# A change to a kernel

A Trainium2 kernel in Tile. Each change is traced through the code before it is run; then its result is given, and at the end why.

## The inputs

From the reference program:

~~~python
D_MODEL = 2048
BATCH = 1
SEQ = 512
DEPTH = 1
HEAD_DIM = 64
RWKV_WIDTH = 3 * D_MODEL // 8
POOL_WIDTH = D_MODEL // 4
SB_WIDTH = D_MODEL - RWKV_WIDTH - POOL_WIDTH
D_MIX = RWKV_WIDTH + POOL_WIDTH + SB_WIDTH
RWKV_HEADS = RWKV_WIDTH // HEAD_DIM
SB_HEADS = SB_WIDTH // HEAD_DIM
DECAY_RANK = 64
ICLR_RANK = 64
POOL_WINDOWS = (2, 4, 8, 16)
POOL_GROUPS = len(POOL_WINDOWS)
POOL_GROUP_WIDTH = POOL_WIDTH // POOL_GROUPS
SB_BLOCK = 128
RMS_EPS = 1e-6
GN_EPS = 64e-5
A_COLS = 4 * RWKV_WIDTH + DECAY_RANK + ICLR_RANK
B_COLS = 2 * POOL_WIDTH
C_COLS = 4 * SB_WIDTH
IN_COLS = A_COLS + B_COLS + C_COLS
kernel_name = "hymba_rwkv7_pool_stickbreak"
_first_inputs = setup_inputs
_narrow_inputs = setup_inputs
~~~

The reference program's inputs, by name, type and shape:

~~~text
x: float32 [1, 512, 2048]
norm_g: float32 [1, 2048]
w_in: float32 [1, 2048, 7296]
mu_a: float32 [1, 3200]
w_up: float32 [1, 64, 768]
w0: float32 [1, 768]
a_up: float32 [1, 64, 768]
a0: float32 [1, 768]
k_k: float32 [1, 768]
k_a: float32 [1, 768]
r_k: float32 [1, 12, 64]
gn_g: float32 [1, 768]
gn_b: float32 [1, 768]
pool_w: float32 [1, 4, 128, 128]
pool_scale: float32 [1, 512]
qn_g: float32 [1, 64]
kn_g: float32 [1, 64]
w_out: float32 [1, 2048, 2048]
~~~

## The kernel

This version passes the check below.

~~~python
import math
from contextlib import ExitStack
import concourse.bass as bass
import concourse.tile as tile
from concourse import mybir
from concourse._compat import with_exitstack
F32 = mybir.dt.float32
F32R = mybir.dt.float32r
AF = mybir.ActivationFunctionType
ALU = mybir.AluOpType
P = 128
D = 2048
T = 512
HD = 64
C = 64
NC_ = T // C
KT = D // P
NPAIR = 6
NPOOL = 4
WINDOWS = (2, 4, 8, 16)
RMS_EPS = 1e-6
GN_EPS = 64e-5
V_G = 0
V_MU = 16
V_W0 = 41
V_A0 = 47
V_KK = 53
V_KA = 59
V_RK = 65
V_GNG = 71
V_GNB = 77
V_PS = 83
V_QN = 87
V_KN = 88
NV = 89
K_ID = 0
K_ONE = 128
K_STRICT = 256
K_INCL = 320
K_ICNT = 384
K_UNIT = 448
NK = 449
NFIRST = 3
BANKS = {"pj": 2, "g": 3, "c": 2, "y": 1}
MARGIN = 1.5
TIGHT = 0.05
AHEAD = 300
EVACUATE = 25
DL = 4.0
def tile_order():
    tiles = [("wdad", 0)]
    for p in range(NPAIR):
        tiles += [("k", p), ("r", p), ("v", p), ("ga", p)]
        tiles += [("cq", p), ("ck", p), ("cv", p), ("cg", p)]
    for g in range(NPOOL):
        tiles += [("pu", g), ("pg", g)]
    return tiles
def tile_column(kind, i):
    rw, dec, pool = 768, 64, 512
    a_cols = 4 * rw + 2 * dec
    base = {
        "r": 0, "k": rw, "v": 2 * rw, "ga": 3 * rw, "wdad": 4 * rw,
        "pu": a_cols, "pg": a_cols + pool,
        "cq": a_cols + 2 * pool, "ck": a_cols + 2 * pool + rw,
        "cv": a_cols + 2 * pool + 2 * rw, "cg": a_cols + 2 * pool + 3 * rw,
    }[kind]
    return base + i * P
TILES = tile_order()
TILE_INDEX = {t: n for n, t in enumerate(TILES)}
MU_TILES = [t for t in TILES if t[0] in ("wdad", "k", "r", "v", "ga")]
MU_INDEX = {t: n for n, t in enumerate(MU_TILES)}
Y_TILE = {("a", i): i for i in range(6)} | {("b", i): 6 + i for i in range(4)} | {("c", i): 10 + i for i in range(6)}
class Pace:
    def __init__(self):
        self.now = 0.0
        self.ready = {}
        self.read = {}
        self.busy = {"dve": [], "act": [], "pool": []}
        self.slots = {}
        self.queue = 0.0
    @staticmethod
    def key(a):
        return a.tensor.name if hasattr(a, "tensor") else a.name
    @staticmethod
    def free(a):
        n = 1
        for e in a.shape[1:]:
            n *= e
        return n
    def place(self, eng, at, cost):
        q = self.busy[eng]
        i, t = 0, at
        for i, (b, e) in enumerate(q):
            if e <= t:
                continue
            if t + cost <= b:
                q.insert(i, (t, t + cost))
                break
            t = e
        else:
            q.append((t, t + cost))
        del q[:-80]
        return t + cost
    def cost(self, eng, f, out, ins):
        n = self.free(out)
        if eng == "act":
            return 0.2 + n * 0.00083
        if eng == "pool":
            if f in ("memset", "affine_select"):
                return 0.2 + n * 0.0015
            return 0.1 + n * 0.0031
        if f == "tensor_tensor_scan":
            n *= 2
        if f in ("tensor_scalar", "memset"):
            n *= 0.5
        return 0.165 + n * 0.00104
    read_psum = frozenset()
    def record(self, eng, f, out, ins):
        at = self.now
        for a in ins:
            at = max(at, self.ready.get(self.key(a), 0.0))
        end = self.place(eng, at, self.cost(eng, f, out, ins))
        self.ready[self.key(out)] = end + 0.12
        for a in ins:
            k = self.key(a)
            self.read[k] = max(self.read.get(k, 0.0), end)
    def matmul(self, out, lhsT, rhs):
        n = self.free(rhs)
        m = self.free(lhsT)
        if rhs.dtype == F32R:
            c = max(n / 2400.0 + 0.010, 0.19 * m / 128)
        else:
            c = max(4 * max(n, 64) / 2400.0, 0.214 if m > 64 else 0.1) * (0.6 if m <= 64 or rhs.shape[0] <= 64 else 1.0)
        self.now += c + 0.004
        self.ready[self.key(out)] = self.now + 0.28
    def transfer(self, out, src):
        at = max(self.now, self.ready.get(self.key(src), 0.0))
        if at < self.now + 1.0:
            at = self.queue = max(at, self.queue) + 0.45
        self.ready[self.key(out)] = at + DL
    def bank(self, tag, bufs, nm):
        q = self.slots.setdefault(tag, [])
        if len(q) >= bufs:
            q.remove(min(q, key=lambda k: self.read.get(k, 1e9)))
        q.append(nm)
    def bank_at(self, tag, bufs):
        q = self.slots.get(tag, [])
        if len(q) < bufs:
            return 0.0
        return min(self.read.get(k, 1e9) for k in q)
class Timed:
    def __init__(self, engine, eng, pace):
        self.engine, self.eng, self.pace = engine, eng, pace
    def __getattr__(self, f):
        call = getattr(self.engine, f)
        if f == "preload_act_table_set":
            return call
        def issue(*args, **kw):
            aps = [a for a in list(args) + list(kw.values()) if hasattr(a, "shape")]
            out = kw["out"] if "out" in kw else args[0]
            ins = [a for a in aps if a is not out]
            if f != "memset":
                self.pace.record(self.eng, f, out, ins)
            return call(*args, **kw)
        return issue
@with_exitstack
def hybrid_trunk_kernel(ctx: ExitStack, tc: tile.TileContext, x, xT, w_in, w_out, vecs, consts, up_w, pool_w, out, tap=None):
    nc = tc.nc
    pace = Pace()
    pe = nc.tensor
    dve, act, pool = Timed(nc.vector, "dve", pace), Timed(nc.scalar, "act", pace), Timed(nc.gpsimd, "pool", pace)
    def dma(out, in_, queue=nc.sync):
        pace.transfer(out, in_)
        queue.dma_start(out=out, in_=in_)
    cp = ctx.enter_context(tc.tile_pool(name="cp", bufs=1))
    hp = ctx.enter_context(tc.tile_pool(name="hp", bufs=1))
    wp = ctx.enter_context(tc.tile_pool(name="wp", bufs=2))
    yp = ctx.enter_context(tc.tile_pool(name="yp", bufs=1))
    rp = ctx.enter_context(tc.tile_pool(name="rp", bufs=1))
    ap = ctx.enter_context(tc.tile_pool(name="ap", bufs=1))
    tp = ctx.enter_context(tc.tile_pool(name="tp", bufs=13))
    dr = ctx.enter_context(tc.tile_pool(name="dr", bufs=2, space=bass.MemoryType.DRAM))
    ps = ctx.enter_context(tc.tile_pool(name="ps", bufs=1, space=bass.MemoryType.PSUM))
    uid = [0]
    def name(s):
        uid[0] += 1
        return f"{s}_{uid[0]}"
    TW = T + 16
    def tmpr(s="tr"):
        return tp.tile([P, TW], F32R, tag="t", name=name(s))[:, 0:T]
    def tmp(s="t", cols=T):
        return tp.tile([P, TW], F32, tag="t", name=name(s))[:, 0:cols]
    def bank(tag, s):
        t = ps.tile([P, 512], F32, tag=tag, bufs=BANKS[tag], name=name(s))
        pace.bank(tag, BANKS[tag], Pace.key(t))
        return t
    def pj():
        return bank("pj", "pj")
    def gb(s="g"):
        return bank("g", s)
    def cb(s="c"):
        return bank("c", s)
    vec = cp.tile([P, NV], F32, name="vec")
    dma(out=vec, in_=vecs)
    kon = cp.tile([P, NK], F32, name="kon")
    ident = kon[:, K_ID:K_ID + P]
    bone = kon[:, K_ONE:K_ONE + P]
    strict = kon[:, K_STRICT:K_STRICT + C]
    incl = kon[:, K_INCL:K_INCL + C]
    unit = kon[:, K_UNIT:K_UNIT + 1]
    ones_c = cp.tile([P, P], F32, name="ones_c")
    dve.memset(ones_c, 1.0)
    bone_r = cp.tile([P, P], F32R, name="bone_r")
    bmean_r = cp.tile([P, P], F32R, name="bmean_r")
    biases = cp.tile([P, 4], F32, name="biases")
    for i, b in enumerate((RMS_EPS, GN_EPS, -0.5, 0.0)):
        dve.memset(biases[:, i:i + 1], b)
    eps_rms, eps_gn, neg_half = biases[:, 0:1], biases[:, 1:2], biases[:, 2:3]
    nvec = cp.tile([P, 14], F32, name="nvec")
    def load_constants():
        dma(out=kon, in_=consts)
        dve.tensor_copy(out=bone_r, in_=bone)
        dve.tensor_scalar(bmean_r, bone, 1.0 / HD, None, ALU.mult)
        dve.tensor_scalar(nvec[:, 0:12], vec[:, V_W0:V_W0 + 12], -1.0, None, ALU.mult)
        dve.tensor_scalar(nvec[:, 12:13], vec[:, V_QN:V_QN + 1], HD ** -0.5, None, ALU.mult)
    amr_flat = rp.tile([P, NC_ * 4 * C], F32, tag="amr", name="amr")
    amr = amr_flat.rearrange("p (c a t) -> p c a t", c=NC_, a=4)
    lt = rp.tile([P, NC_, 2, C], F32, tag="lt", name="lt")
    hh = [hp.tile([P, T], F32R, tag=f"hh{k}", name=f"hh{k}") for k in range(KT)]
    hl = [hp.tile([P, T], F32R, tag=f"hl{k}", name=f"hl{k}") for k in range(KT)]
    rstd = cp.tile([P, T], F32, name="rstd")
    xsum = cp.tile([P, 2, 4], F32, name="xsum")
    warm = ps.tile([P, 512], F32, tag="pj", bufs=BANKS["pj"], name="warm")
    for _ in range(11):
        pe.matmul(warm[:, 0:P], ones_c, ones_c, start=True, stop=True)
    xk = []
    raw0 = {}
    KQ = 4
    for pl, tag, parts in ((ap, "q2", 1), (ap, "k2", 1), (ap, "w30", 1), (rp, "bk", 2), (rp, "bkt", 2), (rp, "rx", 2),
                           (rp, "uv", 2), (None, "amr", 3), (ap, "w20", 1), (ap, "w21", 1)):
        if pl is None:
            xt = amr_flat[:, 0:parts * T].rearrange("p (k t) -> p k t", k=parts)
        else:
            xt = pl.tile([P, parts, T], F32, tag=tag, name=name("x"))
        k = len(xk)
        dma(out=xt, in_=xT[k:k + parts].rearrange("k p t -> p k t"))
        xk += [xt[:, i, :] for i in range(parts)]
        for n in range(NFIRST if len(xk) > 2 else 1):
            j = n if len(xk) > 2 else len(xk) - 1
            kq = 0 if len(xk) < 4 else (len(xk) - 1) // KQ
            if (kq, j) not in raw0:
                raw0[kq, j] = tmp("fr")
                dma(out=raw0[kq, j], in_=w_in[j, :, kq * KQ * P:(kq + 1) * KQ * P])
    def load_h(k):
        g = vec[:, V_G + k:V_G + k + 1]
        act.activation(hh[k], xk[k], AF.Copy, scale=g)
        dve.scalar_tensor_tensor(hl[k], xk[k], g, hh[k].bitcast(F32), ALU.mult, ALU.subtract)
    def row_sums():
        for i in range(8):
            xs = yp.tile([P, D // 2], F32, tag="y12" if i % 2 == 0 else "y14", name=name("xs"))
            dma(out=xs, in_=x[(i // 2) * P:(i // 2 + 1) * P, (i % 2) * (D // 2):(i % 2 + 1) * (D // 2)])
            act.activation(xs, xs, AF.Square, accum_out=xsum[:, i % 2, i // 2:i // 2 + 1])
    def newton_rsqrt(ms, eps, bias, t=None):
        y0 = tmp("y0")
        act.activation(y0, ms, AF.Ln, bias=bias)
        act.activation(y0, y0, AF.Exp, scale=-0.5)
        t = tmp("nt") if t is None else t
        dve.tensor_tensor(t, y0, y0, ALU.mult)
        dve.scalar_tensor_tensor(t, ms, eps, t, ALU.add, ALU.mult)
        dve.tensor_scalar(t, t, -0.5, 1.5, ALU.mult, ALU.add)
        return y0, t
    def emit_rstd():
        rt = cp.tile([P, 3, 4], F32, name="rt")
        ms, y0, t = rt[:, 0, :], rt[:, 1, :], rt[:, 2, :]
        dve.tensor_tensor(ms, xsum[:, 0, :], xsum[:, 1, :], ALU.add)
        dve.tensor_scalar(ms, ms, 1.0 / D, RMS_EPS, ALU.mult, ALU.add)
        act.activation(y0, ms, AF.Ln)
        act.activation(y0, y0, AF.Exp, scale=-0.5)
        dve.tensor_tensor(t, y0, y0, ALU.mult)
        dve.tensor_tensor(t, ms, t, ALU.mult)
        dve.tensor_scalar(t, t, -0.5, 1.5, ALU.mult, ALU.add)
        dve.tensor_tensor(y0, y0, t, ALU.mult)
        dg = tmp("dg")
        for i in range(4):
            dve.tensor_scalar(dg[:, i * P:(i + 1) * P], ident, y0[:, i:i + 1], None, ALU.mult)
        rb = gb("rb")
        pe.matmul(rb, ones_c, dg, start=True, stop=True)
        dve.tensor_copy(out=rstd, in_=rb)
    tasks = []
    def mm(o, lhsT, rhs, start=True, stop=True):
        pe.matmul(o, lhsT, rhs, start=start, stop=stop)
        pace.matmul(o, lhsT, rhs)
    def transpose(o, src):
        pe.transpose(o, src, ident)
        pace.now += 0.11
        pace.ready[Pace.key(o)] = pace.now + 0.28
    def need(*tiles, tag=None, margin=MARGIN):
        def at():
            t = max([pace.ready.get(Pace.key(a), 0.0) for a in tiles] + [0.0])
            return margin + (max(t, pace.bank_at(tag, BANKS[tag])) if tag else t)
        return at
    def soon(*tiles):
        return need(*tiles, margin=-1.5)
    def spawn(gen):
        tasks.append([gen, lambda: 0.0])
    def pump(force=False):
        for t in list(tasks):
            while t in tasks and (force or t[1]() <= pace.now):
                try:
                    t[1] = next(t[0])
                except StopIteration:
                    tasks.remove(t)
                    break
                if t[1] is None:
                    t[1] = lambda: 0.0
                    break
    got = {}
    def split(src):
        h = tmpr("sh")[:, 0:src.shape[-1]]
        l = tmpr("sl")[:, 0:src.shape[-1]]
        act.copy(out=h, in_=src)
        dve.tensor_tensor(l, src, h.bitcast(F32), ALU.subtract)
        return h, l
    def block_sum(o, blocks, parts):
        mm(o, blocks, parts[0], True, False)
        mm(o, blocks, parts[1], False, True)
    HK = KT // 2
    def split_weights(src):
        raw = wp.tile([P, HK * P], F32, tag="raw", bufs=2, name=name("raw"))
        dma(out=raw, in_=src)
        wh = wp.tile([P, HK * P], F32R, tag="wh", name=name("wh"))
        wl = wp.tile([P, HK * P], F32R, tag="wl", name=name("wl"))
        act.copy(out=wh, in_=raw)
        dve.tensor_tensor(wl, raw, wh.bitcast(F32), ALU.subtract)
        return wh, wl
    def three(out_ps, ah, al, bh, bl, first, last):
        mm(out_ps, ah, bh, first, False)
        pump()
        mm(out_ps, ah, bl, False, False)
        pump()
        mm(out_ps, al, bh, False, last)
        pump()
    stream = []
    for n in range(NFIRST, len(TILES)):
        for half in range(2):
            stream.append(w_in[n, :, half * HK * P:(half + 1) * HK * P])
    first_out = len(stream)
    for n in range(4):
        for kk in range(KT // 2):
            stream.append(w_out[n, kk])
    fetched = {}
    def fetch(i):
        if i < len(stream) and i not in fetched:
            with tc.high_priority(offset=AHEAD if i > 1 else 60):
                fetched[i] = split_weights(stream[i])
    def weights(i):
        fetch(i)
        fetch(i + 1)
        return fetched.pop(i)
    def project(n):
        o = pj()
        for half in range(2):
            wh, wl = weights(2 * (n - NFIRST) + half)
            for j in range(HK):
                k = half * HK + j
                sl = slice(j * P, (j + 1) * P)
                three(o, wh[:, sl], wl[:, sl], hh[k], hl[k], k == 0, k == KT - 1)
        return o
    def scaled(o):
        u = tmp("u")
        with tc.high_priority(offset=EVACUATE):
            dve.tensor_tensor(u, o, rstd, ALU.mult)
        return u
    def shifted(o, n, dst=None):
        mu = vec[:, V_MU + MU_INDEX[TILES[n]]:V_MU + MU_INDEX[TILES[n]] + 1]
        u = tmp("u", T + 1)
        pool.memset(u[:, 0:1], 0.0)
        with tc.high_priority(offset=EVACUATE):
            dve.tensor_tensor(u[:, 1:], o, rstd, ALU.mult)
        d = tmp("d")
        pool.tensor_tensor(d, u[:, :T], u[:, 1:], ALU.subtract)
        s = dst if dst is not None else d
        dve.scalar_tensor_tensor(s, d, mu, u[:, 1:], ALU.mult, ALU.add)
        return s
    def sigmoid(src, bias=None, post=None):
        e = tmp("e")
        if bias is None:
            act.activation(e, src, AF.Exp, scale=-1.0)
        else:
            act.activation(e, src, AF.Exp, scale=-1.0, bias=bias)
        pool.tensor_scalar(e, e, 1e18, None, ALU.min)
        act.activation(e, e, AF.Ln, bias=1.0)
        if post is None:
            act.activation(e, e, AF.Exp, scale=-1.0)
        else:
            act.activation(e, e, AF.Exp, scale=-1.0, bias=post)
        return e
    yt = {}
    ypair = {}
    def ytile(branch, i):
        n = Y_TILE[(branch, i)]
        if n >= 12:
            if n - n % 2 not in ypair:
                ypair[n - n % 2] = yp.tile([P, 2 * T], F32, tag=f"y{n - n % 2}", name=f"y{n - n % 2}")
            yt[n] = ypair[n - n % 2][:, n % 2 * T:(n % 2 + 1) * T]
            return yt[n]
        yt[n] = yp.tile([P, T], F32, tag=f"y{n}", name=f"y{n}")
        return yt[n]
    def scratch(slot, s):
        return yp.tile([P, T], F32, tag=f"y{6 + slot}", name=name(s))
    def silu_into(dst, src):
        s = sigmoid(src)
        pool.tensor_tensor(dst, src, s, ALU.mult)
    wd2 = cp.tile([P, T], F32R, name="wd2")
    ad2 = cp.tile([P, T], F32R, name="ad2")
    lo, hi = slice(0, HD), slice(HD, P)
    quad = ((0, lo, hi), (1, hi, lo))
    B = 32
    def rwkv(p):
        col = lambda v: vec[:, v + p:v + p + 1]
        while ("k", p) not in got or (p > 0 and not done.get(("mid", p - 1))):
            yield None
        ks = got.pop(("k", p))
        up = tmp("up", 2 * P)
        dma(out=up, in_=up_w[p])
        uph, upl = split(up)
        sq = tmp("sq")
        act.activation(sq, ks, AF.Square, scale=col(V_KK))
        sqp = split(sq)
        yield need(uph, upl, wd2, tag="g")
        dec = gb("dec")
        mm(dec, uph[:, 0:P], wd2, True, False)
        mm(dec, upl[:, 0:P], wd2, False, True)
        lam = sigmoid(dec, bias=nvec[:, p:p + 1], post=neg_half)
        yield need(ad2, tag="g")
        av = gb("av")
        mm(av, uph[:, P:2 * P], ad2, True, False)
        mm(av, upl[:, P:2 * P], ad2, False, True)
        a = sigmoid(av, bias=nvec[:, 6 + p:7 + p])
        yield need(*sqp, tag="g")
        ss = gb("ss")
        block_sum(ss, bone_r, sqp)
        rn = sq
        dve.tensor_scalar(rn, ss, 1e-24, None, ALU.max)
        act.activation(rn, rn, AF.Ln)
        act.activation(rn, rn, AF.Exp, scale=-0.5)
        c = tmp("c")
        for j in range(NC_):
            cj = slice(j * C, (j + 1) * C)
            dve.tensor_tensor_scan(c[:, cj], unit.to_broadcast([P, C]), lam[:, cj], 0.0, ALU.mult, ALU.add)
        e = tmp("E", NC_ * (C + 1)).rearrange("p (c t) -> p c t", c=NC_)
        pool.memset(e[:, :, 0:1], 1.0)
        c3 = c.rearrange("p (c t) -> p c t", t=C)
        act.activation(e[:, :, 1:], c3, AF.Exp, scale=-1.0)
        ei = lam
        act.activation(ei, c, AF.Exp)
        ei3 = ei.rearrange("p (c t) -> p c t", t=C)
        ec = rp.tile([P, NC_], F32, tag="ec", name=name("ec"))
        pool.tensor_copy(out=ec, in_=e[:, :, C])
        yield soon(rn)
        kkn = rn
        dve.scalar_tensor_tensor(kkn, ks, col(V_KK), rn, ALU.mult, ALU.mult)
        kk3 = kkn.rearrange("p (c t) -> p c t", t=C)
        ba = c
        dve.tensor_tensor(ba, kkn, a, ALU.mult)
        ba3 = ba.rearrange("p (c t) -> p c t", t=C)
        kp = a
        dve.tensor_scalar(a, a, 1.0, col(V_KA), ALU.subtract, ALU.mult)
        dve.scalar_tensor_tensor(kp, a, 1.0, ks, ALU.add, ALU.mult)
        kp3 = kp.rearrange("p (c t) -> p c t", t=C)
        while p > 0 and not done.get(("rwkv", p - 1)):
            yield None
        bk = rp.tile([P, NC_, 2, C], F32, tag="bk", name=name("bk"))
        for h, s, other in quad:
            pool.memset(amr[other, :, h, :], 0.0)
            dve.scalar_tensor_tensor(bk[s, :, h, :], ba3[s], -1.0, ei3[s], ALU.mult, ALU.mult)
            dve.tensor_tensor(bk[s, :, 1 - h, :], kp3[s], ei3[s], ALU.mult)
            dve.tensor_tensor(amr[s, :, h, :], kk3[s], e[s, :, 0:C], ALU.mult)
        while ("r", p) not in got:
            yield None
        rs = got.pop(("r", p))
        r3 = rs.rearrange("p (c t) -> p c t", t=C)
        dve.tensor_tensor(amr[lo, :, 2, :], r3[lo], e[lo, :, 1:], ALU.mult)
        pool.tensor_tensor(amr[hi, :, 3, :], r3[hi], e[hi, :, 1:], ALU.mult)
        m1 = tmp("m1")
        dve.scalar_tensor_tensor(m1, rs, col(V_RK), kp, ALU.mult, ALU.mult)
        yield soon(rs)
        bkt = rp.tile([P, NC_, P], F32, tag="bkt", name=name("bkt"))
        rx = rp.tile([P, NC_, 2, C], F32, tag="rx", name=name("rx"))
        ms = strict.rearrange("p (o t) -> p o t", o=1)
        mi = incl.rearrange("p (o t) -> p o t", o=1)
        for half in range(2):
            cs = slice(4 * half, 4 * half + 4)
            for h, s, other in quad:
                yield need(*([amr_flat, bk] if half == 0 and h == 0 else []), tag="g")
                g = gb("gm")
                for j in range(4):
                    cc = 4 * half + j
                    mm(g[:, j * P:(j + 1) * P], bk[:, cc, :, :], amr[:, cc, h:4:2, :])
                g4 = g.rearrange("p (c a t) -> p c a t", c=4, a=2)
                dve.tensor_tensor(lt[s, cs, h, :], g4[s, :, 0, :], ms[s].to_broadcast([HD, 4, C]), ALU.mult)
                dve.tensor_tensor(amr[other, cs, h, :], g4[other, :, 0, :], ms[other].to_broadcast([HD, 4, C]), ALU.mult)
                dve.tensor_tensor(rx[:, cs, h, :], g4[:, :, 1, :], mi.to_broadcast([P, 4, C]), ALU.mult)
        s1 = dr.tile([32, B, B], F32, tag="s1", name=name("s1"))
        s2 = dr.tile([32, B, B], F32, tag="s2", name=name("s2"))
        s1v = s1.rearrange("(c h b) s t -> s c h b t", h=2, b=2)
        s2v = s2.rearrange("(c h b) s t -> s c h b t", h=2, b=2)
        for h in range(2):
            for b in range(2):
                r0 = h * HD + b * B
                dma(out=s1v[:, :, h, b, :], in_=lt[r0:r0 + B, :, h, b * B:(b + 1) * B])
        for half in range(2):
            yield need(bk, tag="g")
            tr = gb("tr")
            for j in range(4):
                transpose(tr[:, j * P:(j + 1) * P], bk[:, 4 * half + j, :, :])
            act.copy(out=bkt[:, 4 * half:4 * half + 4, :], in_=tr.rearrange("p (c t) -> p c t", c=4))
        nblk = rp.tile([P, B, B], F32, tag="bk", name=name("nblk"))
        xblk = tmp("xblk", 8 * B).rearrange("p (i t) -> p i t", t=B)
        s1r = s1.rearrange("k (i g) t -> g k i t", g=4)
        s2r = s2.rearrange("k (i g) t -> g k i t", g=4)
        for r in range(4):
            dma(out=nblk[r * B:(r + 1) * B], in_=s1)
        dma(out=xblk, in_=s1r)
        yield soon(xblk)
        pr = tmp("pr")
        for j in range(1, B - 1):
            m = B - 1 - j
            ni = (j + 3) // 4
            prv = pr[:, :ni * m].rearrange("p (s t) -> p s t", t=m)
            dve.tensor_tensor(prv, xblk[:, 0:ni, j:j + 1].to_broadcast([P, ni, m]),
                              nblk[:, j:j + 1, j + 1:B].to_broadcast([P, ni, m]), ALU.mult)
            dve.tensor_tensor(xblk[:, 0:ni, j + 1:B], xblk[:, 0:ni, j + 1:B], prv, ALU.add)
            if j % 6 == 0:
                yield soon(xblk)
        for r in range(4):
            dve.memset(xblk.rearrange("p i t -> p (i t)")[r * B:(r + 1) * B, r:8 * B:B + 4], 1.0)
        dma(out=s2r, in_=xblk)
        for h in range(2):
            for b in range(2):
                r0 = h * HD + b * B
                dma(out=lt[r0:r0 + B, :, h, b * B:(b + 1) * B], in_=s2v[:, :, h, b, :])
        while ("v", p) not in got:
            yield None
        vs = got.pop(("v", p))
        m1p = split(m1)
        yield need(*m1p, tag="g")
        bn = gb("bn")
        block_sum(bn, bone_r, m1p)
        bv = scratch(0, "bv")
        dve.tensor_tensor(bv, bn, vs, ALU.mult)
        uv = rp.tile([P, NC_, 2, C], F32, tag="uv", name=name("uv"))
        yield need(vs, tag="g")
        vt = gb("vt")
        for j in range(4):
            transpose(vt[:, j * P:(j + 1) * P], vs[:, j * P:(j + 1) * P])
        vt4 = vt.rearrange("p (c h v) -> p c h v", c=4, h=2)
        for h, dst in ((0, hi), (1, lo)):
            for par, src in ((0, lo), (1, hi)):
                dve.tensor_copy(out=uv[dst, par::2, h, :], in_=vt4[src, :, h, :])
        yield soon(lt)
        xt = tmp("xt", NC_ * B)
        xt3 = xt.rearrange("p (c t) -> p c t", t=B)
        for h in range(2):
            dve.transpose(xt3[h * HD:h * HD + B], lt[h * HD:h * HD + B, :, h, 0:B])
        yield need(xt, tag="g")
        q1 = gb("q1")
        w1 = tmp("w1", NC_ * B)
        for cc in range(NC_):
            for h in range(2):
                r0 = h * HD
                mm(q1[r0 + B:r0 + 2 * B, cc * B:(cc + 1) * B], lt[r0:r0 + B, cc, h, B:C], xt3[r0:r0 + B, cc, :])
        for h in range(2):
            r0 = h * HD + B
            dve.tensor_copy(out=w1[r0:r0 + B, :], in_=q1[r0:r0 + B, :NC_ * B])
        yield need(w1, tag="g")
        q2 = gb("q2")
        for cc in range(NC_):
            for h in range(2):
                r0 = h * HD
                mm(q2[r0:r0 + B, cc * B:(cc + 1) * B], w1[r0 + B:r0 + C, cc * B:(cc + 1) * B], lt[r0 + B:r0 + C, cc, h, B:C])
        for h in range(2):
            r0 = h * HD
            dve.tensor_copy(out=lt[r0:r0 + B, :, h, B:C], in_=q2[r0:r0 + B, :NC_ * B].rearrange("p (c t) -> p c t", t=B))
        done[("mid", p)] = True
        y = scratch(1, "yc")
        for h, s, o in quad:
            pool.memset(uv[s, 0, h, :], 0.0)
        for cc in range(NC_):
            last = cc + 1 == NC_
            yield need(amr_flat, uv, tag="c", margin=TIGHT)
            wus = cb("wus")
            wps, ups, sps = wus[:, 0:P], wus[:, P:P + C], wus[:, 2 * P:3 * P]
            mm(wps, amr[:, cc, 0:2, :], uv[:, cc, :, :])
            wsb = rp.tile([P, C], F32, tag="wsb", bufs=2, name=name("wsb"))
            dve.tensor_copy(out=wsb[lo, :], in_=wps[lo, 0:C])
            dve.tensor_copy(out=wsb[hi, :], in_=wps[hi, C:P])
            if not last:
                se = rp.tile([P, C], F32, tag="se", bufs=2, name=name("se"))
                for h, s, o in quad:
                    pool.tensor_scalar(se[s, :], uv[s, cc, h, :], ec[s, cc:cc + 1], None, ALU.mult)
            yield need(wsb, lt, tag="y" if cc % 4 == 0 else None, margin=TIGHT)
            mm(ups, lt[:, cc, :, :], wsb)
            if cc % 4 == 0:
                ybank = bank("y", "y")
            yps = ybank[:, (cc % 4) * P:(cc % 4 + 1) * P]
            mm(yps, uv[:, cc, :, :], amr[:, cc, 2:4, :], True, False)
            dve.tensor_copy(out=uv[lo, cc, 0, :], in_=ups[lo, :])
            dve.tensor_copy(out=uv[hi, cc, 1, :], in_=ups[hi, :])
            yield need(uv, margin=TIGHT + 0.1)
            if not last:
                mm(sps, bkt[:, cc, :], uv[:, cc, :, :])
                for h, s, o in quad:
                    dve.scalar_tensor_tensor(uv[s, cc + 1, h, :], sps[s, h * C:(h + 1) * C], ec[s, cc:cc + 1], se[s, :], ALU.mult, ALU.add)
            mm(yps, uv[:, cc, :, :], rx[:, cc, :, :], False, True)
            if cc % 4 == 3:
                y4 = ybank.rearrange("p (c h t) -> p c h t", c=4, h=2)
                yo = y[:, (cc - 3) * C:(cc + 1) * C].rearrange("p (c t) -> p c t", t=C)
                for h, s, o in quad:
                    act.copy(out=yo[s], in_=y4[s, :, h, :])
        done[("rwkv", p)] = True
        yp2 = split(y)
        yield need(*yp2, tag="g")
        mu = gb("mu")
        block_sum(mu, bmean_r, yp2)
        dve.tensor_tensor(y, y, mu, ALU.subtract)
        sq = tmp("sq")
        act.activation(sq, y, AF.Square)
        sqp = split(sq)
        yield need(*sqp, tag="g")
        var = gb("var")
        block_sum(var, bmean_r, sqp)
        act.activation(sq, var, AF.Ln, bias=eps_gn)
        act.activation(sq, sq, AF.Exp, scale=-0.5)
        dve.scalar_tensor_tensor(y, y, col(V_GNG), sq, ALU.mult, ALU.mult)
        dve.scalar_tensor_tensor(y, y, col(V_GNB), bv, ALU.add, ALU.add)
        gate = yt[Y_TILE[("a", p)]]
        dve.tensor_tensor(gate, y, gate, ALU.mult)
        done[("gn", p)] = True
    def attention(p):
        qk = []
        for kind, gain, slot in (("cq", nvec[:, 12:13], 2), ("ck", vec[:, V_KN:V_KN + 1], 3)):
            while (kind, p) not in got:
                yield None
            raw = got.pop((kind, p))
            dst = scratch(slot, kind)
            sq = tmp("qs")
            act.activation(sq, raw, AF.Square)
            sqp = split(sq)
            yield need(*sqp, tag="g")
            ms = gb("qm")
            block_sum(ms, bmean_r, sqp)
            y0, t = newton_rsqrt(ms, RMS_EPS, eps_rms, sq)
            dve.scalar_tensor_tensor(raw, raw, gain, y0, ALU.mult, ALU.mult)
            dve.tensor_tensor(dst, raw, t, ALU.mult)
            qk.append(dst)
        q, k = qk
        yield need(q, k)
        kr = tmpr("kr")
        act.copy(out=kr, in_=k)
        klo = tmpr("klo")
        dve.tensor_tensor(klo, k, kr.bitcast(F32), ALU.subtract)
        head = []
        for h in range(2):
            s = slice(h * HD, (h + 1) * HD)
            other = hi if h == 0 else lo
            q2 = ap.tile([P, T], F32R, tag="q2", name=name("q2"))
            k2 = ap.tile([P, T], F32R, tag="k2", name=name("k2"))
            act.copy(out=q2[s, :], in_=q[s, :])
            dve.tensor_tensor(q2[other, :], q[s, :], q2[s, :].bitcast(F32), ALU.subtract)
            dve.tensor_copy(out=k2[s, :], in_=kr[s, :])
            act.copy(out=k2[other, :], in_=k[s, :])
            kl2 = ap.tile([P, T], F32R, tag="kl2", name=name("kl2"))
            pool.tensor_copy(out=kl2[s, :], in_=klo[s, :])
            pool.tensor_copy(out=kl2[other, :], in_=klo[s, :])
            blocks = {}
            for segs, width in ((((3, 0),), 512), (((2, 0), (0, 384)), 512), (((1, 0),), 256)):
                yield need(q2, k2, kl2, tag="g")
                z = gb("z")
                for i, off in segs:
                    mm(z[:, off:off + (i + 1) * P], q2[:, i * P:(i + 1) * P], k2[:, 0:(i + 1) * P], True, False)
                    mm(z[:, off:off + (i + 1) * P], q2[:, i * P:(i + 1) * P], kl2[:, 0:(i + 1) * P], False, True)
                zz = z[:, 0:width]
                n = ap.tile([P, 512], F32, tag="n", bufs=2, name=name("n"))
                n = n[:, 0:width]
                act.activation(n, zz, AF.Abs)
                act.activation(n, n, AF.Exp, scale=-1.0)
                act.activation(n, n, AF.Ln, bias=1.0)
                dve.scalar_tensor_tensor(n, zz, 0.0, n, ALU.max, ALU.add)
                d0 = segs[0][0] * P
                nd = len(segs)
                pat = [[0, nd], [-1, P]] if nd > 1 else [[-1, P]]
                diag = lambda t: t[:, d0:d0 + nd * P].rearrange("p (a t) -> p a t", a=nd) if nd > 1 else t[:, d0:d0 + P]
                pool.affine_select(out=diag(n), in_=diag(n), pattern=pat, compare_op=ALU.is_gt, fill=0.0, base=0, channel_multiplier=1)
                w = ap.tile([P, width], F32, tag=f"w{segs[0][0]}{h}", name=name("w"))
                for i, off in segs:
                    sg = slice(off, off + (i + 1) * P)
                    dve.tensor_tensor_scan(w[:, sg][:, ::-1], unit.to_broadcast([P, (i + 1) * P]), n[:, sg][:, ::-1], 0.0, ALU.mult, ALU.add)
                dve.tensor_tensor(w, zz, w, ALU.subtract)
                pool.affine_select(out=diag(w), in_=diag(w), pattern=pat, compare_op=ALU.is_gt, fill=-1e5, base=0, channel_multiplier=1)
                act.activation(w, w, AF.Exp)
                for i, off in segs:
                    for j in range(i + 1):
                        blocks[(i, j)] = w[:, off + j * P:off + (j + 1) * P]
            head.append(blocks)
            if h == 0:
                while ("cv", p) not in got:
                    yield None
                vs = got.pop(("cv", p))
                yield need(vs, tag="g", margin=MARGIN + 2.0)
                vt = ap.tile([P, 4, P], F32, tag="vt", name=name("vt"))
                vps = gb("vps")
                for j in range(4):
                    transpose(vps[:, j * P:(j + 1) * P], vs[:, j * P:(j + 1) * P])
                act.copy(out=vt, in_=vps.rearrange("p (j c) -> p j c", j=4))
        o = None
        for js, width in (((0,), 512), ((1, 3), 512), ((2,), 256)):
            parts = []
            for h in range(2):
                yield need(*head[h].values(), tag="g", margin=MARGIN + 2.0)
                tps = gb("wT")
                pos = {}
                off = 0
                for j in js:
                    pos[j] = slice(off, off + T - j * P)
                    for i in range(j, 4):
                        transpose(tps[:, off:off + P], head[h][(i, j)])
                        off += P
                home = {(0, 0): "q2", (0, 1): "k2", (1, 0): "kl2", (2, 0): "q2", (2, 1): "k2"}.get((js[0], h))
                wt = ap.tile([P, T], F32, tag=home, name=name("wt"))[:, 0:width] if home else tmp("wt", width)
                (dve.tensor_copy if h == 0 else act.copy)(out=wt, in_=tps[:, 0:width])
                parts.append(wt)
            yield need(*parts, vt, tag="g" if o is None else None)
            if o is None:
                o = gb("o")
            for j in js:
                for h, s in ((0, lo), (1, hi)):
                    mm(o[s, j * P:T], vt[:, j, s], parts[h][:, pos[j]], j == 0, j == 2)
        while ("cg", p) not in got:
            yield None
        y = yt[Y_TILE[("c", p)]]
        dve.tensor_tensor(y, o, y, ALU.mult)
        done[("att", p)] = True
    def pooling(g):
        while ("pu", g) not in got:
            yield None
        u = got.pop(("pu", g))
        win = WINDOWS[g]
        pw = tmp("pw", P)
        dma(out=pw, in_=pool_w[g])
        cur = u
        span = 1
        while span < win:
            nxt = tmp("psum", 16 + T)
            pool.memset(nxt[:, 0:16], 0.0)
            dve.tensor_tensor(nxt[:, 16:], cur[:, 16:], cur[:, 16 - span:16 + T - span], ALU.add)
            cur = nxt
            span *= 2
        d = tmp("pd")
        dve.scalar_tensor_tensor(d, cur[:, 16:], 1.0 / win, u[:, 16:], ALU.mult, ALU.subtract)
        edge = tp.tile([P, 16], F32, tag="edge", bufs=1, name=name("edge"))
        dve.tensor_tensor(edge[:, 0:win], cur[:, 16:16 + win], kon[:, K_ICNT + g * 16:K_ICNT + g * 16 + win], ALU.mult)
        dve.tensor_tensor(d[:, 0:win], edge[:, 0:win], u[:, 16:16 + win], ALU.subtract)
        while ("pg", g) not in got:
            yield None
        yield need(d, pw, tag="g")
        o = gb("po")
        mm(o, pw, d)
        y = yt[Y_TILE[("b", g)]] = got.pop(("pg", g))
        dve.scalar_tensor_tensor(y, o, vec[:, V_PS + g:V_PS + g + 1], y, ALU.mult, ALU.mult)
        done[("pool", g)] = True
    done = {}
    act.preload_act_table_set("natural_log_exp_and_others")
    def finish(n, o):
        kind, i = TILES[n]
        if kind == "wdad":
            wa = shifted(o, n)
            th = act.activation(wa[lo, :], wa[lo, :], AF.Tanh)
            with tc.issue_after(th.ins):
                act.preload_act_table_set("natural_log_exp_and_others")
            act.copy(out=wd2[lo, :], in_=wa[lo, :])
            dve.tensor_tensor(wd2[hi, :], wa[lo, :], wd2[lo, :].bitcast(F32), ALU.subtract)
            act.copy(out=ad2[hi, :], in_=wa[hi, :])
            dve.tensor_tensor(ad2[lo, :], wa[hi, :], ad2[hi, :].bitcast(F32), ALU.subtract)
        elif kind in ("k", "r", "v"):
            got[(kind, i)] = shifted(o, n)
        elif kind == "ga":
            silu_into(ytile("a", i), shifted(o, n))
        elif kind in ("cq", "ck", "cv"):
            got[(kind, i)] = scaled(o)
        elif kind == "cg":
            silu_into(ytile("c", i), scaled(o))
            got[(kind, i)] = True
        elif kind == "pu":
            u = tmp("pu", 16 + T)
            pool.memset(u[:, 0:16], 0.0)
            dve.tensor_tensor(u[:, 16:], o, rstd, ALU.mult)
            got[(kind, i)] = u
        else:
            u = scaled(o)
            silu_into(u, u)
            got[(kind, i)] = u
    first = [bank(("c", "c", "y")[n], "first") for n in range(NFIRST)]
    for kq in range(KT // KQ):
        parts = []
        for j in range(KQ):
            load_h(kq * KQ + j)
            if j < NFIRST:
                raw = raw0[kq, j]
                fh, fl = (yp.tile([P, T], F32R, tag=f"y{6 * (kq % 2) + 2 * j + i}", name=name("first")) for i in range(2))
                act.copy(out=fh, in_=raw)
                dve.tensor_tensor(fl, raw, fh.bitcast(F32), ALU.subtract)
                parts.append((fh, fl))
        for j in range(KQ):
            k = kq * KQ + j
            for n in range(NFIRST):
                sl = slice(j * P, (j + 1) * P)
                three(first[n], parts[n][0][:, sl], parts[n][1][:, sl], hh[k], hl[k], k == 0, k == KT - 1)
    load_constants()
    with tc.high_priority(offset=100):
        row_sums()
    for h, s, other in quad:
        pool.memset(amr[other, :, 2 + h, :], 0.0)
        pool.memset(lt[s, :, 1 - h, :], 0.0)
    def begin():
        yield need(xsum, tag="g")
        emit_rstd()
        for n in range(NFIRST):
            finish(n, first[n])
    spawn(begin())
    for p in range(NPAIR):
        spawn(rwkv(p))
        spawn(attention(p))
    for g in range(NPOOL):
        spawn(pooling(g))
    for n in range(NFIRST, len(TILES)):
        finish(n, project(n))
    order = list(range(6)) + list(range(10, 16)) + list(range(6, 10))
    while len(tasks) > 1:
        pump(True)
    yh, yl = {}, {}
    def split_y(i):
        k = order[i]
        while 6 <= k < 10 and tasks:
            pump(True)
        yh[k] = hp.tile([P, T], F32R, tag=f"hh{i}", name=f"yh{k}")
        yl[k] = hp.tile([P, T], F32R, tag=f"hl{i}", name=f"yl{k}")
        act.copy(out=yh[k], in_=yt[k])
        dve.tensor_tensor(yl[k], yt[k], yh[k].bitcast(F32), ALU.subtract)
    tags = ("c", "c", "y") + ("g",) * 3 + ("pj",) * 2
    used = 0
    for nb in range(4):
        accs = []
        for tb in range(4):
            accs.append(bank(tags[used % 8], "oacc"))
            used += 1
        for i2 in range(KT // 2):
            if nb == 0:
                split_y(2 * i2)
                split_y(2 * i2 + 1)
            wh, wl = weights(first_out + nb * (KT // 2) + i2)
            for tb in range(4):
                ts_ = slice(tb * P, (tb + 1) * P)
                for i in (2 * i2, 2 * i2 + 1):
                    k = order[i]
                    sl = slice((i % 2) * 512, (i % 2) * 512 + 512)
                    three(accs[tb], yh[k][:, ts_], yl[k][:, ts_], wh[:, sl], wl[:, sl], i == 0, i == KT - 1)
        for tb in range(4):
            xr = tmp("xr")
            dma(out=xr, in_=x[tb * P:(tb + 1) * P, nb * 512:(nb + 1) * 512])
            dve.tensor_tensor(xr, accs[tb], xr, ALU.add)
            dma(out=out[tb * P:(tb + 1) * P, nb * 512:(nb + 1) * 512], in_=xr)
    if tap is not None:
        for i in range(KT):
            dma(out=tap[i], in_=yt[i])
def _pack(inputs):
    import numpy as np
    f = {n: np.asarray(a) for n, a in inputs.items()}
    x = np.ascontiguousarray(f["x"][0])
    xT = np.ascontiguousarray(x.T).reshape(KT, P, T)
    w = f["w_in"][0]
    w_in = np.empty((len(TILES), P, KT, P), w.dtype)
    for n, (kind, i) in enumerate(TILES):
        c0 = tile_column(kind, i)
        w_in[n] = w[:, c0:c0 + P].reshape(KT, P, P).transpose(1, 0, 2)
    w_in = w_in.reshape(len(TILES), P, KT * P)
    order = list(range(6)) + list(range(10, 16)) + list(range(6, 10))
    wo = f["w_out"][0].reshape(KT, P, 4, 512)[order]
    w_out = np.ascontiguousarray(wo.reshape(KT // 2, 2, P, 4, 512).transpose(3, 0, 2, 1, 4)).reshape(4, KT // 2, P, 1024)
    vecs = np.zeros((P, NV), x.dtype)
    def put(at, v):
        v = np.asarray(v).reshape(-1, P)
        vecs[:, at:at + v.shape[0]] = v.T
    put(V_G, f["norm_g"][0])
    for n, (kind, i) in enumerate(MU_TILES):
        c0 = tile_column(kind, i)
        put(V_MU + n, f["mu_a"][0][c0:c0 + P])
    put(V_W0, f["w0"][0])
    put(V_A0, f["a0"][0])
    put(V_KK, f["k_k"][0])
    put(V_KA, f["k_a"][0])
    put(V_RK, f["r_k"][0])
    put(V_GNG, f["gn_g"][0])
    put(V_GNB, f["gn_b"][0])
    put(V_PS, f["pool_scale"][0])
    put(V_QN, np.tile(f["qn_g"][0], 2))
    put(V_KN, np.tile(f["kn_g"][0], 2))
    consts = np.zeros((P, NK), np.float32)
    i = np.arange(P)
    consts[:, K_ID:K_ID + P] = np.eye(P)
    consts[:, K_ONE:K_ONE + P] = (i[:, None] // HD) == (i[None, :] // HD)
    t = np.arange(C)
    consts[:, K_STRICT:K_STRICT + C] = (i[:, None] % C) < t[None, :]
    consts[:, K_INCL:K_INCL + C] = (i[:, None] % C) <= t[None, :]
    for g, win in enumerate(WINDOWS):
        consts[:, K_ICNT + 16 * g:K_ICNT + 16 * g + 16] = 1.0 / np.minimum(np.arange(1, 17), win)
    consts[:, K_UNIT] = 1.0
    ups = np.stack([np.tile(f[n][0], (2, 1)).reshape(P, NPAIR, P) for n in ("w_up", "a_up")], axis=2)
    up_w = ups.transpose(1, 0, 2, 3).reshape(NPAIR, P, 2 * P)
    return {
        "x": x, "xT": xT, "w_in": w_in, "w_out": w_out, "vecs": vecs, "consts": consts,
        "up_w": np.ascontiguousarray(up_w), "pool_w": np.ascontiguousarray(f["pool_w"][0]),
    }
def kernel(**inputs):
    import numpy as np
    import concourse.bacc as bacc
    from concourse.bass_utils import run_bass_kernel_spmd
    arrays = _pack(inputs)
    nc = bacc.Bacc("TRN2", target_bir_lowering=False, num_devices=1)
    args = {}
    for n, a in arrays.items():
        args[n] = nc.dram_tensor(f"in_{n}", a.shape, mybir.dt.from_np(a.dtype), kind="ExternalInput").ap()
    out = nc.dram_tensor("out_0", (T, D), F32, kind="ExternalOutput").ap()
    with tile.TileContext(nc) as tc:
        hybrid_trunk_kernel(tc, *args.values(), out)
    r = run_bass_kernel_spmd(nc, [{f"in_{n}": a for n, a in arrays.items()}], core_ids=[0])
    return np.asarray(r.results[0]["out_0"]).reshape(1, T, D)
~~~

## The check

Each version is built for the chip and then run in the instruction-level simulator with its race detector on. The run must end, and the outputs must be finite and agree with the reference within bounds. A version can fail by a data race, a semaphore race, a deadlock, NaN or inf, wrong values, a read of memory that it has not written, or a refusal by the build. The simulator fills memory that was never written with NaN and refuses most reads of bytes that still belong to an earlier tile. Tile gives a tile its slot at its first write; tiles of one tag take their slots in the order in which the code first writes them, while other ready work may be reordered; a deadlock over slots is found when the kernel is built.

## Change 1, to the kernel above

~~~diff
--- before.py
+++ after.py
@@ -46,6 +46,7 @@
 TIGHT = 0.05
 AHEAD = 300
 EVACUATE = 25
+SCAN = 40
 DL = 4.0
 def tile_order():
     tiles = [("wdad", 0)]
@@ -416,6 +417,34 @@
     lo, hi = slice(0, HD), slice(HD, P)
     quad = ((0, lo, hi), (1, hi, lo))
     B = 32
+    def inverse(p, s1, s2):
+        nblk = rp.tile([P, B, B], F32, tag="bk", name=name("nblk"))
+        xblk = tmp("xblk", 8 * B).rearrange("p (i t) -> p i t", t=B)
+        s1r = s1.rearrange("k (i g) t -> g k i t", g=4)
+        s2r = s2.rearrange("k (i g) t -> g k i t", g=4)
+        for r in range(4):
+            dma(out=nblk[r * B:(r + 1) * B], in_=s1)
+        dma(out=xblk, in_=s1r)
+        yield soon(xblk)
+        pr = tmp("pr")
+        for j in range(1, B - 1):
+            m = B - 1 - j
+            ni = (j + 3) // 4
+            prv = pr[:, :ni * m].rearrange("p (s t) -> p s t", t=m)
+            dve.tensor_tensor(prv, xblk[:, 0:ni, j:j + 1].to_broadcast([P, ni, m]),
+                              nblk[:, j:j + 1, j + 1:B].to_broadcast([P, ni, m]), ALU.mult)
+            dve.tensor_tensor(xblk[:, 0:ni, j + 1:B], xblk[:, 0:ni, j + 1:B], prv, ALU.add)
+            if j % 3 == 0:
+                yield soon(xblk)
+        for r in range(4):
+            dve.memset(xblk.rearrange("p i t -> p (i t)")[r * B:(r + 1) * B, r:8 * B:B + 4], 1.0)
+        dma(out=s2r, in_=xblk)
+        s2v = s2.rearrange("(c h b) s t -> s c h b t", h=2, b=2)
+        for h in range(2):
+            for b in range(2):
+                r0 = h * HD + b * B
+                dma(out=lt[r0:r0 + B, :, h, b * B:(b + 1) * B], in_=s2v[:, :, h, b, :])
+        done[("inv", p)] = True
     def rwkv(p):
         col = lambda v: vec[:, v + p:v + p + 1]
         while ("k", p) not in got or (p > 0 and not done.get(("mid", p - 1))):
@@ -504,7 +533,6 @@
         s1 = dr.tile([32, B, B], F32, tag="s1", name=name("s1"))
         s2 = dr.tile([32, B, B], F32, tag="s2", name=name("s2"))
         s1v = s1.rearrange("(c h b) s t -> s c h b t", h=2, b=2)
-        s2v = s2.rearrange("(c h b) s t -> s c h b t", h=2, b=2)
         for h in range(2):
             for b in range(2):
                 r0 = h * HD + b * B
@@ -515,31 +543,7 @@
             for j in range(4):
                 transpose(tr[:, j * P:(j + 1) * P], bk[:, 4 * half + j, :, :])
             act.copy(out=bkt[:, 4 * half:4 * half + 4, :], in_=tr.rearrange("p (c t) -> p c t", c=4))
-        nblk = rp.tile([P, B, B], F32, tag="bk", name=name("nblk"))
-        xblk = tmp("xblk", 8 * B).rearrange("p (i t) -> p i t", t=B)
-        s1r = s1.rearrange("k (i g) t -> g k i t", g=4)
-        s2r = s2.rearrange("k (i g) t -> g k i t", g=4)
-        for r in range(4):
-            dma(out=nblk[r * B:(r + 1) * B], in_=s1)
-        dma(out=xblk, in_=s1r)
-        yield soon(xblk)
-        pr = tmp("pr")
-        for j in range(1, B - 1):
-            m = B - 1 - j
-            ni = (j + 3) // 4
-            prv = pr[:, :ni * m].rearrange("p (s t) -> p s t", t=m)
-            dve.tensor_tensor(prv, xblk[:, 0:ni, j:j + 1].to_broadcast([P, ni, m]),
-                              nblk[:, j:j + 1, j + 1:B].to_broadcast([P, ni, m]), ALU.mult)
-            dve.tensor_tensor(xblk[:, 0:ni, j + 1:B], xblk[:, 0:ni, j + 1:B], prv, ALU.add)
-            if j % 6 == 0:
-                yield soon(xblk)
-        for r in range(4):
-            dve.memset(xblk.rearrange("p i t -> p (i t)")[r * B:(r + 1) * B, r:8 * B:B + 4], 1.0)
-        dma(out=s2r, in_=xblk)
-        for h in range(2):
-            for b in range(2):
-                r0 = h * HD + b * B
-                dma(out=lt[r0:r0 + B, :, h, b * B:(b + 1) * B], in_=s2v[:, :, h, b, :])
+        spawn(inverse(p, s1, s2))
         while ("v", p) not in got:
             yield None
         vs = got.pop(("v", p))
@@ -558,6 +562,8 @@
         for h, dst in ((0, hi), (1, lo)):
             for par, src in ((0, lo), (1, hi)):
                 dve.tensor_copy(out=uv[dst, par::2, h, :], in_=vt4[src, :, h, :])
+        while not done.get(("inv", p)):
+            yield None
         yield soon(lt)
         xt = tmp("xt", NC_ * B)
         xt3 = xt.rearrange("p (c t) -> p c t", t=B)
@@ -593,8 +599,9 @@
             wps, ups, sps = wus[:, 0:P], wus[:, P:P + C], wus[:, 2 * P:3 * P]
             mm(wps, amr[:, cc, 0:2, :], uv[:, cc, :, :])
             wsb = rp.tile([P, C], F32, tag="wsb", bufs=2, name=name("wsb"))
-            dve.tensor_copy(out=wsb[lo, :], in_=wps[lo, 0:C])
-            dve.tensor_copy(out=wsb[hi, :], in_=wps[hi, C:P])
+            with tc.high_priority(offset=SCAN):
+                dve.tensor_copy(out=wsb[lo, :], in_=wps[lo, 0:C])
+                dve.tensor_copy(out=wsb[hi, :], in_=wps[hi, C:P])
             if not last:
                 se = rp.tile([P, C], F32, tag="se", bufs=2, name=name("se"))
                 for h, s, o in quad:
@@ -605,13 +612,15 @@
                 ybank = bank("y", "y")
             yps = ybank[:, (cc % 4) * P:(cc % 4 + 1) * P]
             mm(yps, uv[:, cc, :, :], amr[:, cc, 2:4, :], True, False)
-            dve.tensor_copy(out=uv[lo, cc, 0, :], in_=ups[lo, :])
-            dve.tensor_copy(out=uv[hi, cc, 1, :], in_=ups[hi, :])
+            with tc.high_priority(offset=SCAN):
+                dve.tensor_copy(out=uv[lo, cc, 0, :], in_=ups[lo, :])
+                dve.tensor_copy(out=uv[hi, cc, 1, :], in_=ups[hi, :])
             yield need(uv, margin=TIGHT + 0.1)
             if not last:
                 mm(sps, bkt[:, cc, :], uv[:, cc, :, :])
-                for h, s, o in quad:
-                    dve.scalar_tensor_tensor(uv[s, cc + 1, h, :], sps[s, h * C:(h + 1) * C], ec[s, cc:cc + 1], se[s, :], ALU.mult, ALU.add)
+                with tc.high_priority(offset=SCAN):
+                    for h, s, o in quad:
+                        dve.scalar_tensor_tensor(uv[s, cc + 1, h, :], sps[s, h * C:(h + 1) * C], ec[s, cc:cc + 1], se[s, :], ALU.mult, ALU.add)
             mm(yps, uv[:, cc, :, :], rx[:, cc, :, :], False, True)
             if cc % 4 == 3:
                 y4 = ybank.rearrange("p (c h t) -> p c h t", c=4, h=2)
~~~

### Trace

1. Hunks, in order.
- `SCAN = 40`: a new priority offset.
- New generator `inverse(p, s1, s2)`: the moved block. It touches `nblk` (pool `rp`, tag `bk`, 1 slot), `xblk` and `pr` (tag `t`, 13 slots), DRAM `s1`/`s2` and `lt`. It yields at `j % 3` instead of `j % 6` and sets `done[("inv", p)]`.
- `s2v` leaves `rwkv`.
- The inline block becomes `spawn(inverse(p, s1, s2))`.
- `while not done.get(("inv", p))` is added before `yield soon(lt)`.
- Three `tc.high_priority(offset=SCAN)` wraps, on the `wsb` copies, the `uv[.., cc]` copies and the `uv[s, cc + 1]` updates. No semaphores are written by hand.

2. Names. `B`, `lt`, `rp` and `dma` exist before `inverse` is defined. `done = {}` is bound before the first `spawn`. `s2v` is rebuilt inside `inverse`, and `rwkv` uses it nowhere else. Shapes and operands are copied unchanged.

3. Is `s1` written before `inverse` reads it? The four `dma(out=s1v[:, :, h, b, :], ...)` are traced before the spawn. They cover (c h b) = 8·2·2 = 32 blocks. `pump` walks `list(tasks)`, so `inverse` starts one pump later at the earliest. The reads are traced after the writes, and Tile draws the dependency.

4. Slot `bk`. `nblk` takes the single slot once `bk` is released. The last readers of `bk` are `transpose(tr[...], bk[:, 4 * half + j, :, :])`, traced above the spawn. The next `bk` (pair p+1) waits for `done[("rwkv", p)]`, which lies below the new `inv` wait. The order `bk`, `nblk`, `bk` holds.

5. The loop. j=1: m=30, ni=1. j=15: m=16, ni=4, 64 columns. j=30: m=1, ni=8. All fit in `pr` (512). Yields fall at j=3, 6, …, 30. Between them, other tasks trace DVE work on other tiles; only `inverse` names `xblk`, `pr` and `nblk`. The arithmetic is the same.

6. Can `lt` be read before the inverse returns? The first reader is `dve.transpose(xt3[...], lt[h * HD:h * HD + B, :, h, 0:B])`. It stands below `while not done.get(("inv", p))`, and the flag is set after the four `dma(out=lt[...])`. The code between the spawn and that wait touches `m1`, `vs`, `bv`, `uv` and two `g` banks, never `lt`.

7. `uv` is now written earlier. All readers of `uv` for p−1 are in the scan loop above `done[("rwkv", p - 1)]`, which pair p has already waited for. Closed by that wait.

8. `bv = scratch(0, "bv")`, tag `y6`, one slot, also comes earlier. The `bv` of p−1 is last read after `done[("rwkv", p - 1)]`, behind two `need` yields (`mu`, `var`). Can the new `bv` be traced first? Pair p must pass `soon(rs)`, four `gm` yields, two `tr` yields and `need(*m1p)`. By the `Pace` costs, the six `bk`/`amr` ops take about 4 µs, so the first `gm` is near +7. The four groups end near +13, and `split(m1)` plus margin brings `bn` to about +17. The norm of p−1 traces its last part near +11. Under `pump(True)`, p−1 runs to its end first. The old read comes first, by an estimated margin only.

9. The drain `while len(tasks) > 1: pump(True)`. Suppose pair 5 is still before or inside its inverse when the last tile finishes. Then `rwkv(5)` yields `None`, `pooling(3)` and `inverse` finish, and one task is left. The loop exits, and `split_y(5)` at `i2 = 2` reads `yt[5]` before `dve.tensor_tensor(gate, y, gate, ALU.mult)`. That would give finite wrong values. Does that state arise? ("k", 5) is tile 41 and the last tile is 56. Each tile is 48 matmuls of 512/2400 + 0.014 ≈ 0.227 µs, about 11 µs, so at least 165 µs of `pace.now` follow. From `k` to the end of the inverse: gates and `bk` about 30 µs, `gm` and `tr` 10, two DMA hops 9, 60 small DVE ops about 15–20. That is near 70 µs. A lag of 90 µs would be needed, more than a pair's 88 µs of projection. The change shortens the chain. The state is not reached on these numbers; the remaining scan, about 50 µs, also fits.

10. Tag `t`, 13 slots. Before, `rwkv` held `m1`, `vs`, `xblk`, `pr` during the inverse: 4. Now `split(m1)` can overlap: `m1`, `sh`, `sl`, `vs`, `xblk`, `pr`, which is 6 at the peak. `m1` dies at the subtract, `sh`/`sl` at `bn`, and `vs` at the `vt` transposes, so most of the inverse holds 2. At that time `e`, `kp`, `ba`, `ei` and `rs` are dead, and `rwkv(p + 1)` is blocked on `("mid", p)`. About 45–50 µs after `k`, `finish` is on `ga` or `cq`, using at most 3 (`u`, `d`, `e`). Attention of p adds `raw`, `sq`, two parts and `y0`, 5. The tail of attention p−1 adds one `wt`. These do not all coincide: `raw` is the `u` of `finish`, and `ga` precedes it. Likely sums are 6+3+1 = 10 or 6+5 = 11. The exact interleaving depends on `Pace` and cannot be formed by hand, so some risk of a slot cycle remains.

11. `g` banks, 3 slots. `inverse` uses no PSUM. `bn` and `vt` are each read right after their matmuls, before any `None` yield, so no bank is held across the `inv` wait.

12. The priority wraps. `wsb` copies read `wps` after its matmul, a tracked read after write. `dve.tensor_copy(out=uv[lo, cc, 0, :], ...)` overwrites state that `mm(yps, uv[:, cc, :, :], amr[...], True, False)` and the `se` multiply read first; both are traced earlier, so the copy waits whatever its priority. The `uv[s, cc + 1]` update needs `sps` and `se`.

13. Could faster updates put the opening matmul of chunk cc+1 before the closing one of cc in `ybank`? The Trainium skill, "PSUM — Partial Sum Buffer", states that a starting matmul clears the written-bits of the whole bank, so that order matters. The closing `mm(yps, ..., False, True)` is ready once the `uv[cc]` copies land. The next opening needs `sps` and the update after those same copies, and is traced later, behind `wps` and `ups`, at unchanged priority. The closing matmul is ready earlier and ranks earlier.

14. Weighing. No fault is certain. Possible ones, by when they are met: a slot cycle at build on tag `t` or `y6` (steps 10, 8), then wrong values from the early drain exit (step 9), which needs a lag the timing does not show. The riskiest new access is the read of `lt` after a write now made by another task, closed by `while not done.get(("inv", p))`. The forecast is a pass.

Verdict before the run: it passes the check (chance of passing: 69 in 100).

### Result

The version deadlocked.

~~~text
DeadlockException: Deadlock detected!
Tile wus_1304_7991 (needed by I-7992, InstMatmult from kernel.py::292) is waiting for a slot of tag 'c' of pool 'ps' (bufs=2); all of that tag's slots are held by oacc_1277_7714, oacc_1278_7715.
Tile y_1307_8000 (needed by I-8001, InstMatmult from kernel.py::292) is waiting for a slot of tag 'y' of pool 'ps' (bufs=1); all of that tag's slots are held by oacc_1279_7716.
Tile wh_1354_8269 (needed by I-8271, InstTensorCopy from kernel.py::165) is waiting for a slot of tag 'wh' of pool 'wp' (bufs=2); all of that tag's slots are held by wh_1340_8189, wh_1351_8239.
Tile raw_1359_8327 (needed by I-8328, InstDMACopy from kernel.py::175) is waiting for a slot of tag 'raw' of pool 'wp' (bufs=2); all of that tag's slots are held by raw_1353_8267, raw_1356_8297.
If the tiles on a line above must be live at the same time, raise bufs= for their tag or give some of them another tag.
  line 943, in kernel: with tile.TileContext(nc) as tc:
~~~

## Trying a fix

Step 9 found this exit. uids 1299–1303 fit xt, q1, w1, q2 and yc of rwkv(5), so wus_1304 and y_1307 follow oacc_1277 to oacc_1279: its scan is traced at split_y(12). The drain must also wait for ("gn", 5), before accumulators and split_y(5).

~~~diff
--- before.py
+++ after.py
@@ -846,5 +846,5 @@
         finish(n, project(n))
     order = list(range(6)) + list(range(10, 16)) + list(range(6, 10))
-    while len(tasks) > 1:
+    while len(tasks) > 1 or not done.get(("gn", NPAIR - 1)):
         pump(True)
     yh, yl = {}, {}
~~~

With rwkv(5) alone left, one more forced pump traces its scan and gate before any accumulator takes tags c and y, and before split_y(5) reads yt[5]. A lone pooling(3) is still deferred. The loop ends, since the inverse finishes under force. No storage is added. The stopped build could hide a later value fault in the scan, but no tag t or y6 wait was reported, so a pass is likely. Chance of passing: 88 in 100.

The patched version passed the check.

The pass confirms the exit condition as the cause: with `("gn", NPAIR - 1)` in it, the scan of pair 5 finds its banks. For tags `t` and `y6` it shows that this build does not deadlock, not that a line of the code keeps the estimated spacing; the patched version was not run on a chip. The patch cures the fault and keeps all of change 1. It gives up only tracing the rest of `rwkv(5)` among the first output matmuls.

## Why change 1 failed

A `None` yield breaks a task out of a forced pass, so a count of tasks is no proof that the last one is `pooling(3)`.

In the passing kernel every `None` wait of `rwkv(5)` was met by the drain, so one pass finished it. The new wait on `done[("inv", p)]` ended that protection.

An `oacc` is freed only by `dve.tensor_tensor(xr, accs[tb], xr, ALU.add)`. Likely `xr`, tag `t`, queues behind the tiles of `split(y)`, which need the scan; the check's rule is that one tag's tiles are first written in code order.

By the code, the early read of `yt[5]` would also give wrong values on a chip, were the banks enough to build it (not run).

On a chip. The build stops while the instructions are being ordered, so no program exists and nothing reaches a chip.

The trace in hindsight. Step 9 described the exact state, then dismissed it: "The state is not reached on these numbers". It counted from the arrival of `("k", 5)` and dismissed a lag of 90 µs as too large, although the waits on `("mid", p - 1)` and `("rwkv", p - 1)` let lag carry over from pair to pair. "The change shortens the chain" was unchecked; the inverse loop yields 10 times instead of 5. No line closed the case, only an estimate; the patched version closes it with a line.

Step 9 also stopped at "That would give finite wrong values". It never read on to `tags = ("c", "c", "y") + ...`, the tags of `wus` and `ybank`, where the leftover task meets held banks at build time. Step 14 therefore looked for the slot cycle only in `t` and `y6`, and named the `lt` read as the riskiest access.

To carry over. When a change spawns a new task and makes another wait on it with a `None` yield, rerun the drain loop's exit condition by hand with the waiter left last. If no line forbids that state, check which pool tags its remaining code needs against those that the following code holds, and which tiles the following code reads before the waiter has written them; a timing estimate does not close it.
